# Regrouped layout for the residual rows, with matching router weights, norm weights and residual reads

A Trainium2 kernel in raw Bass, reviewed for correctness before it was run.

## The reference

~~~python
import math
import jax, jax.numpy as jnp
from jax import lax
import numpy as np
D_MODEL = 1024
BATCH = 1
SEQ = 256
DEPTH = 1
ATT_HEADS = 8
ATT_HEAD_DIM = 64
ATT_WIDTH = ATT_HEADS * ATT_HEAD_DIM
MOBA_BLOCK = 256
MOBA_TOPK = 3
MOBA_QBLOCK = 16
ROPE_THETA = 10000.0
HGRN_HEADS = 4
HGRN_KEY_DIM = 128
HGRN_VAL_DIM = 128
HGRN_FDIM = HGRN_HEADS * HGRN_KEY_DIM
HGRN_VDIM = HGRN_HEADS * HGRN_VAL_DIM
HGRN_CHUNK = 64
N_EXPERTS = 32
TOP_K = 4
D_EXPERT = 1024
SWIGLU_LIMIT = 7.0
SWIGLU_ALPHA = 1.702
MOE_BLOCK = 128
RMS_EPS = 1e-6
NEG = -1e30
IN_WIDTHS = [ATT_WIDTH, ATT_WIDTH, ATT_WIDTH,
             HGRN_FDIM, HGRN_FDIM, HGRN_VDIM, HGRN_VDIM,
             D_MODEL, D_MODEL]
D_IN = sum(IN_WIDTHS)
IN_SPLITS = list(np.cumsum(IN_WIDTHS)[:-1].tolist())
kernel_name = 'hybrid_moba_hgrn2_moe_block'
def rmsnorm(x, w):
    xf = x.astype(jnp.float32)
    y = xf * lax.rsqrt(jnp.mean(xf * xf, axis=-1, keepdims=True) + RMS_EPS)
    return (y * w.astype(jnp.float32)).astype(x.dtype)
def apply_rope(t, pos):
    dh = t.shape[-1]
    half = dh // 2
    inv = ROPE_THETA ** (-(jnp.arange(half, dtype=jnp.float32) * 2.0 / dh))
    ang = pos.astype(jnp.float32)[:, None] * inv[None, :]
    cos, sin = jnp.cos(ang), jnp.sin(ang)
    tf = t.astype(jnp.float32)
    t1, t2 = tf[..., :half], tf[..., half:]
    out = jnp.concatenate([t1 * cos - t2 * sin, t2 * cos + t1 * sin], axis=-1)
    return out.astype(t.dtype)
def moba_attention(q, k, v):
    B, H, S, Dh = q.shape
    nb = -(-S // MOBA_BLOCK)
    pad = nb * MOBA_BLOCK - S
    kp = jnp.pad(k, ((0, 0), (0, 0), (0, pad), (0, 0)))
    vp = jnp.pad(v, ((0, 0), (0, 0), (0, pad), (0, 0)))
    kb = kp.reshape(B, H, nb, MOBA_BLOCK, Dh)
    vb = vp.reshape(B, H, nb, MOBA_BLOCK, Dh)
    cnt = jnp.minimum(S - jnp.arange(nb) * MOBA_BLOCK, MOBA_BLOCK).astype(jnp.float32)
    kmean = kb.astype(jnp.float32).sum(axis=3) / cnt[None, None, :, None]
    k_sel = min(MOBA_TOPK, nb)
    scale = Dh ** -0.5
    bi = jnp.arange(B)[:, None, None, None]
    hi = jnp.arange(H)[None, :, None, None]
    def one_qblock(qi):
        q0 = qi * MOBA_QBLOCK
        qblk = lax.dynamic_slice_in_dim(q, q0, MOBA_QBLOCK, axis=2).astype(jnp.float32)
        cur = q0 // MOBA_BLOCK
        qpos = q0 + jnp.arange(MOBA_QBLOCK)
        gate = jnp.einsum('bhqd,bhnd->bhqn', qblk, kmean)
        gate = jnp.where(jnp.arange(nb)[None, None, None, :] < cur, gate, NEG)
        _, sel = lax.top_k(gate, k_sel)
        sel_ok = sel < cur
        ks = kb[bi, hi, sel]
        vs = vb[bi, hi, sel]
        s_sel = jnp.einsum('bhqd,bhqjkd->bhqjk', qblk, ks) * scale
        s_sel = jnp.where(sel_ok[..., None], s_sel, NEG).reshape(B, H, MOBA_QBLOCK, k_sel * MOBA_BLOCK)
        ko = lax.dynamic_slice_in_dim(kp, cur * MOBA_BLOCK, MOBA_BLOCK, axis=2)
        vo = lax.dynamic_slice_in_dim(vp, cur * MOBA_BLOCK, MOBA_BLOCK, axis=2)
        kpos = cur * MOBA_BLOCK + jnp.arange(MOBA_BLOCK)
        s_own = jnp.einsum('bhqd,bhkd->bhqk', qblk, ko) * scale
        s_own = jnp.where(kpos[None, :] <= qpos[:, None], s_own, NEG)
        p = jax.nn.softmax(jnp.concatenate([s_sel, s_own], axis=-1), axis=-1)
        p_sel = p[..., :k_sel * MOBA_BLOCK].reshape(B, H, MOBA_QBLOCK, k_sel, MOBA_BLOCK)
        p_own = p[..., k_sel * MOBA_BLOCK:]
        out = (jnp.einsum('bhqjk,bhqjkd->bhqd', p_sel, vs)
               + jnp.einsum('bhqk,bhkd->bhqd', p_own, vo))
        return out.astype(q.dtype)
    outs = lax.map(one_qblock, jnp.arange(S // MOBA_QBLOCK))
    return outs.transpose(1, 2, 0, 3, 4).reshape(B, H, S, Dh)
def hgrn2(q_in, f_in, i_in, g_in, lb, norm_w):
    B, S, _ = q_in.shape
    H, dk, dv, C = HGRN_HEADS, HGRN_KEY_DIM, HGRN_VAL_DIM, HGRN_CHUNK
    nc = S // C
    qf = jax.nn.silu(q_in.astype(jnp.float32))
    f = lb.astype(jnp.float32) + (1.0 - lb.astype(jnp.float32)) * jax.nn.sigmoid(f_in.astype(jnp.float32))
    logf = jnp.log(f)
    kf = 1.0 - f
    iv = i_in.astype(jnp.float32)
    def to_chunks(t, d):
        return t.reshape(B, nc, C, H, d).transpose(1, 0, 3, 2, 4)
    causal = jnp.tril(jnp.ones((C, C), dtype=bool))
    def step(state, xs):
        qc, kc, ic, lc = xs
        b = jnp.cumsum(lc, axis=2)
        diff = b[:, :, :, None, :] - b[:, :, None, :, :]
        decay = jnp.exp(jnp.where(causal[None, None, :, :, None], diff, -jnp.inf))
        attn = jnp.einsum('bhtd,bhsd,bhtsd->bhts', qc, kc, decay)
        o = (jnp.einsum('bhts,bhsv->bhtv', attn, ic)
             + jnp.einsum('bhtd,bhdv->bhtv', qc * jnp.exp(b), state))
        b_last = b[:, :, -1:, :]
        state = (jnp.exp(b_last[:, :, 0, :])[..., None] * state
                 + jnp.einsum('bhsd,bhsv->bhdv', kc * jnp.exp(b_last - b), ic))
        return state, o
    s0 = jnp.zeros((B, H, dk, dv), jnp.float32)
    _, o = lax.scan(step, s0, (to_chunks(qf, dk), to_chunks(kf, dk), to_chunks(iv, dv), to_chunks(logf, dk)))
    o = o.transpose(1, 0, 3, 2, 4).reshape(B, S, H, dv)
    o = o * lax.rsqrt(jnp.mean(o * o, axis=-1, keepdims=True) + RMS_EPS)
    o = o * norm_w.astype(jnp.float32).reshape(H, dv)
    o = o.reshape(B, S, H * dv) * jax.nn.silu(g_in.astype(jnp.float32))
    return o.astype(q_in.dtype)
def moe_ffn(h, router_w, router_b, w_gate_up, b_gate_up, w_down, b_down):
    B, S, D = h.shape
    T = B * S
    A = T * TOP_K
    hf = h.reshape(T, D)
    logits = (hf @ router_w).astype(jnp.float32) + router_b.astype(jnp.float32)
    top_v, top_e = lax.top_k(logits, TOP_K)
    top_w = jax.nn.softmax(top_v, axis=-1)
    e_flat = top_e.reshape(A)
    w_flat = top_w.reshape(A)
    tok_flat = jnp.repeat(jnp.arange(T, dtype=jnp.int32), TOP_K)
    order = jnp.argsort(e_flat)
    e_sorted = e_flat[order]
    counts = jnp.bincount(e_flat, length=N_EXPERTS)
    start = jnp.cumsum(counts) - counts
    padded = (counts + MOE_BLOCK - 1) // MOE_BLOCK * MOE_BLOCK
    pend = jnp.cumsum(padded)
    pstart = pend - padded
    dest = pstart[e_sorted] + (jnp.arange(A) - start[e_sorted])
    P = A + N_EXPERTS * MOE_BLOCK
    nblk = P // MOE_BLOCK
    row_tok = jnp.zeros((P,), jnp.int32).at[dest].set(tok_flat[order])
    row_w = jnp.zeros((P,), jnp.float32).at[dest].set(w_flat[order])
    blk_e = jnp.minimum(jnp.sum((jnp.arange(nblk) * MOE_BLOCK)[:, None] >= pend[None, :], axis=1), N_EXPERTS - 1)
    xg = hf[row_tok].reshape(nblk, MOE_BLOCK, D)
    def expert_block(args):
        xb, e = args
        gu = xb @ w_gate_up[e] + b_gate_up[e]
        gate = jnp.minimum(gu[:, 0::2], SWIGLU_LIMIT)
        up = jnp.clip(gu[:, 1::2], -SWIGLU_LIMIT, SWIGLU_LIMIT)
        glu = gate * jax.nn.sigmoid(gate * SWIGLU_ALPHA)
        return ((up + 1.0) * glu) @ w_down[e] + b_down[e]
    yg = lax.map(expert_block, (xg, blk_e)).reshape(P, D)
    out = jnp.zeros((T, D), jnp.float32).at[row_tok].add(yg.astype(jnp.float32) * row_w[:, None])
    return out.astype(h.dtype).reshape(B, S, D)
def setup_inputs(seed: int = 0) -> dict:
    key = jax.random.key(seed)
    ks = jax.random.split(key, 16)
    f32 = jnp.float32
    nrm = lambda k, shape, s: jax.random.normal(k, shape, f32) * s
    return {
        'x': jax.random.normal(ks[0], (BATCH, SEQ, D_MODEL), f32),
        'norm1_w': 1.0 + nrm(ks[1], (DEPTH, D_MODEL), 0.02),
        'w_in': nrm(ks[2], (DEPTH, D_MODEL, D_IN), D_MODEL ** -0.5),
        'moba_up': nrm(ks[3], (DEPTH, ATT_WIDTH, D_MODEL), ATT_WIDTH ** -0.5),
        'hgrn_lb_logits': nrm(ks[4], (DEPTH + 1, HGRN_FDIM), 0.1),
        'hgrn_norm_w': 1.0 + nrm(ks[5], (DEPTH, HGRN_VDIM), 0.02),
        'hgrn_up': nrm(ks[6], (DEPTH, HGRN_VDIM, D_MODEL), HGRN_VDIM ** -0.5),
        'w_out': nrm(ks[7], (DEPTH, D_MODEL, D_MODEL), D_MODEL ** -0.5),
        'norm2_w': 1.0 + nrm(ks[8], (DEPTH, D_MODEL), 0.02),
        'router_w': nrm(ks[9], (DEPTH, D_MODEL, N_EXPERTS), D_MODEL ** -0.5),
        'router_b': nrm(ks[10], (DEPTH, N_EXPERTS), 0.01),
        'w_gate_up': nrm(ks[11], (DEPTH, N_EXPERTS, D_MODEL, 2 * D_EXPERT), D_MODEL ** -0.5),
        'b_gate_up': nrm(ks[12], (DEPTH, N_EXPERTS, 2 * D_EXPERT), 0.01),
        'w_down': nrm(ks[13], (DEPTH, N_EXPERTS, D_EXPERT, D_MODEL), D_EXPERT ** -0.5),
        'b_down': nrm(ks[14], (DEPTH, N_EXPERTS, D_MODEL), 0.01),
        'final_norm_w': 1.0 + nrm(ks[15], (D_MODEL,), 0.02),
    }
def reference(x, norm1_w, w_in, moba_up, hgrn_lb_logits, hgrn_norm_w, hgrn_up, w_out,
              norm2_w, router_w, router_b, w_gate_up, b_gate_up, w_down, b_down, final_norm_w):
    B, S, D = x.shape
    pos = jnp.arange(S, dtype=jnp.int32)
    lb_table = jnp.cumsum(jax.nn.softmax(hgrn_lb_logits.astype(jnp.float32), axis=0), axis=0)
    def heads(t):
        return t.reshape(B, S, ATT_HEADS, ATT_HEAD_DIM).transpose(0, 2, 1, 3)
    for l in range(DEPTH):
        h = rmsnorm(x, norm1_w[l])
        proj = h @ w_in[l]
        q_a, k_a, v_a, q_b, f_b, i_b, g_b, gate_a, gate_b = jnp.split(proj, IN_SPLITS, axis=-1)
        q_a = apply_rope(heads(q_a), pos)
        k_a = apply_rope(heads(k_a), pos)
        y_a = moba_attention(q_a, k_a, heads(v_a)).transpose(0, 2, 1, 3).reshape(B, S, ATT_WIDTH)
        y_b = hgrn2(q_b, f_b, i_b, g_b, lb_table[l], hgrn_norm_w[l])
        mixed = (jax.nn.sigmoid(gate_a) * (y_a @ moba_up[l])
                 + jax.nn.sigmoid(gate_b) * (y_b @ hgrn_up[l]))
        x = x + mixed @ w_out[l]
        h2 = rmsnorm(x, norm2_w[l])
        x = x + moe_ffn(h2, router_w[l], router_b[l], w_gate_up[l], b_gate_up[l], w_down[l], b_down[l])
    return rmsnorm(x, final_norm_w)
_drawn_inputs = setup_inputs
def setup_inputs(seed=0):
    import zlib
    import numpy as np
    out = dict(_drawn_inputs(seed))
    spreads = {}
    factors = {'hgrn_lb_logits': 3.13,
     'hgrn_norm_w': 2.697,
     'b_gate_up': 8.0,
     'b_down': 8.0,
     'final_norm_w': 2.867}
    for name, (base, spread) in spreads.items():
        noise = np.random.default_rng([zlib.crc32(name.encode()), seed]).standard_normal(out[name].shape)
        drawn = base * np.exp(spread * noise) if base else spread * noise
        out[name] = __import__('jax').numpy.asarray(drawn.astype(out[name].dtype))
    for name, factor in factors.items():
        out[name] = (out[name] * factor).astype(out[name].dtype)
    return out
~~~

## The kernel before

This version passed the check below.

Parts that the change does not touch are left out, as marked.

~~~python
import concourse.bass as bass
from concourse import mybir
from contextlib import ExitStack
F32 = mybir.dt.float32
F32R = mybir.dt.float32r
I32 = mybir.dt.int32
ALU = mybir.AluOpType
ACT = mybir.ActivationFunctionType
AX = mybir.AxisListType
P = 128
T = 256
TT = T // P
D = 1024
KD = D // P
HEADS, DH = 8, 64
GH, GK = 4, 128
CHUNK = 64
E = 32
TOPK = 4
CAP = 64
ROUNDS = T // CAP
DE = 1024
LIMIT, ALPHA = 7.0, 1.702
EPS = 1e-6
NEG = -1e30
BANKS = 8
SLOTS = 11
PAIRS = E // 2
SCALE = DH ** -0.5
GROUP = 512
RING = 3
QA, KA, VA, QB, FB, IB, GB, GA0, GA1, GB0, GB1 = range(11)
LEVELS = [6, 5, 4, 3, 2, 1, 0]
NMASK = 7
DIAG = 6
LOADS = [FB, QB, QA, KA, VA, IB, GB, GA0, GA1, GB0, GB1, "mu", "hu", "wo0", "wo1"]
GATES = [("g0", GB, 0), ("g1", GB, 1)] + [(f"ga{j}", GA0 + j // 2, j % 2) for j in range(4)] + \
    [(f"gb{j}", GB0 + j // 2, j % 2) for j in range(4)]
PIECES = [(FB, 1, "dve", ("C", 0), None), (QB, 0, "dve", ("C", 1), None), (QB, 1, "dve", ("B", 1), "f0")] + \
# ... lines 40 to 47 left out
AT_PIECE = {(p[0], p[1]): n for n, p in enumerate(PIECES)}
# ... lines 49 to 73 left out
OWN_BANK = {"wo00": 0, "wo10": 1, "wo01": 2, "x1T00": 3, "x1T10": 4, "x1T01": 5, "wo11": 0, "lg0": 1, "lg1": 3, "x1T11": 4,
            "pos0": 5, "pos1": 2, "all": 7, "wT": 6}
OWN_BANK.update({"hu0": 2, "hu1": 3, "mT0": 4, "hu2": 5, "mT1": 2, "hu3": 3, "mT2": 6, "mT3": 7})
UNITS = bank_units()
AT_UNIT = {name: n for n, (name, _) in enumerate(UNITS)}
BANK_OF = [OWN_BANK.get(name, n % BANKS) for n, (name, _) in enumerate(UNITS)]
BANK_USER = {UNITS[n][0]: [UNITS[m][0] for m in range(n) if BANK_OF[m] == BANK_OF[n]][-1:] for n in range(len(UNITS))}
# ... lines 81 to 95 left out
def hybrid_block(nc, A, out):
    ctx = ExitStack()
    with ctx:
        def sb(name, shape, dt=F32):
            return ctx.enter_context(nc.sbuf_tensor(name, shape, dt))
        def sem(name):
            return ctx.enter_context(nc.semaphore(name))
        with ExitStack() as early:
            def over(name, pages, dt=F32R):
                return early.enter_context(nc.sbuf_tensor(name, [P, 1024 * pages], dt))[:]
            mix_hi = over("mix_hi", 2)
            ya_hi, ya_lo = (mix_hi[:, 1024 * n:1024 * n + 1024].rearrange("p (k t) -> p k t", k=4) for n in range(2))
            mix_hi = mix_hi.rearrange("p (k t) -> p k t", k=KD)
            mix_lo = over("mix_lo", 2).rearrange("p (k t) -> p k t", k=KD)
            hT_lo = over("hT_lo", 2)
            o_hi, o_lo = (hT_lo[:, 1024 * n:1024 * n + 1024].rearrange("p (k t) -> p k t", k=4) for n in range(2))
            hT_lo = hT_lo.rearrange("p (k t) -> p k t", k=KD)
            over("skip_m6e", 2, F32)
            hi_b = over("hi_b", 4)
            hi_d = over("hi_d", 4)
            over("skip_s1", 4, F32)
            hi_c = over("hi_c", 4)
            over("skip_s12", 4, F32)
            hi_a = over("hi_a", 4)
            w_lo = [over(f"w_lo{s}", 4) for s in range(RING)]
            over("skip_s8", 4, F32)
            hT_hi = over("hT_hi", 2).rearrange("p (k t) -> p k t", k=KD)
            over("skip_b2", 1, F32)
            FRONT = early.enter_context(nc.sbuf_tensor("FRONT", [P, 512], F32))[:]
            MSK = early.enter_context(nc.sbuf_tensor("MSK", [P, 512], I32))[:, 0:NMASK * CHUNK]
            MSK = MSK.rearrange("p (m t) -> p m t", t=CHUNK)
        with ExitStack() as later:
            later.enter_context(nc.sbuf_tensor("skip_m0", [P, 1024 * 5], F32))
            bias_parts = later.enter_context(nc.sbuf_tensor("bias_parts", [P, 1024], F32R))[:]
            later.enter_context(nc.sbuf_tensor("skip_m6", [P, 1024 + 768], F32))
            pick = later.enter_context(nc.sbuf_tensor("pick", [P, 256], F32R))[:].rearrange("p (f g s) -> p f g s", f=2, g=2)
        M = sb("M", [P, 8 * 1024])
        W = sb("W", [P, SLOTS * 4096])
        S = W[:, 4096:9 * 4096].rearrange("p (s n) -> p s n", s=8)
        B = W[:, 10 * 4096:11 * 4096]
        XN = B.rearrange("p (t d) -> p t d", d=D)[:, 0:TT]
        X = sb("X", [P, TT, D])
        CST = sb("CST", [P, 512])
        ROWS = sb("ROWS", [32, P])
        COLS = sb("COLS", [P, 32])
        SMALL = sb("SMALL", [P, 672])
# ... lines 142 to 148 left out
        SF = W[:, 4096:9 * 4096]
# ... lines 150 to 155 left out
        PT = page(4, 3).rearrange("p (h c) -> p h c", h=HEADS)
        DD = [page(8), page(9)]
        KQ = [page(10), page(11)]
        KX = page(12)
        logf = page(3)
        AT = page(14).rearrange("p (g f t) -> p g f t", g=2 * GH, f=2)
        CT = page(15)[:, 0:512].rearrange("p (h t) -> p h t", h=GH)
# ... lines 163 to 165 left out
        QKT = mpage(0, 2).rearrange("p (a j t) -> p a j t", a=2, j=4)
        qT, kT = QKT[:, 0], QKT[:, 1]
        VI = mpage(2, 2).rearrange("p (a t n) -> p a t n", a=2, t=TT)
        va, ib = VI[:, 0], VI[:, 1]
        HT = mpage(4, 2).rearrange("p (k t) -> p k t", k=KD)
        HT1 = mpage(8, 2).rearrange("p (k t) -> p k t", k=KD)
        SM = mpage(6, 2)[:, 0:1536].rearrange("p (b c) -> p b c", b=4)
# ... lines 173 to 176 left out
        SELT = sb("SELT", [P, T])
        RW = SELT[:].rearrange("p (k e) -> p k e", k=KD)
        RB = SMALL[:, 640:640 + E]
        bias_raw = [mpage(6), mpage(1)]
        DN_B = mpage(6)[0:E, :]
# ... lines 182 to 184 left out
        FW = mpage(6)
        squares_junk = mpage(7)[:, 512:1024]
        hTe = mpage(0).rearrange("p (k s) -> p k s", k=KD)
        Y = mpage(1)
        gate, up = mpage(2)[:, 0:512], mpage(2)[:, 512:1024]
        sg, act = mpage(3)[:, 0:512], mpage(3)[:, 512:1024]
        OUT = mpage(2, 2).rearrange("p (t d) -> p t d", t=TT)
        out_junk = mpage(4)[:, 0:512]
        actT = [mpage(4)[:, 512 * b:512 * b + 512].rearrange("p (c s) -> p c s", c=4) for b in range(2)]
        selT = SELT[:]
        sel = mpage(7)[:, 0:256].rearrange("p (t s) -> p t s", t=TT)
        selw = mpage(7)[:, 256:512].rearrange("p (t s) -> p t s", t=TT)
        wT = mpage(7)[0:E, 512:768]
        def slots(n, count=1):
            at = (n + 1) % SLOTS
            return W[:, 4096 * at:4096 * (at + count)]
        def h3(ap):
            return ap.rearrange("p (h t) -> p h t", h=GH)
        n1w, n2c = COLS[:, 0:8], COLS[:, 20:28]
        lbrow0, lbrow1, hnw = COLS[:, 8:12], COLS[:, 12:16], COLS[:, 16:20]
        n2w = SMALL[:, 616:624]
        ss, rstd, eps = SMALL[:, 0:2], SMALL[:, 2:4], SMALL[:, 4:5]
        rroot = SMALL[:, 5:7]
        lb, oml, lbd = SMALL[:, 8:12], SMALL[:, 12:16], SMALL[:, 16:20]
        dec = SMALL[:, 20:28]
        mx = SMALL[:, 28:30]
        nmx, rsum, rinv = SMALL[:, 32:48], SMALL[:, 48:64], SMALL[:, 64:80]
        top8 = SMALL[:, 80:96].rearrange("p (t c) -> p t c", t=TT)
        cgt, need, nm4, wsum, wrec = (SMALL[:, 96 + 2 * j:98 + 2 * j] for j in range(5))
        CM = SMALL[:, 110:111]
        ssp = SMALL[:, 111:115].rearrange("p (t n) -> p t n", t=TT)
        ssb = SMALL[:, 115:117]
        lg = SMALL[:, 128:192].rearrange("p (t c) -> p t c", t=TT)
# ... lines 218 to 223 left out
        CMI = sb("CMI", [1, 1], I32)
# ... lines 225 to 230 left out
        def mixed_chunk(mix, j):
            return mix[:, 4 * (j // 2):4 * (j // 2) + 4, P * (j % 2):P * (j % 2) + P]
        def raw_part(what, j, lo=False):
            s, kn = LOADS.index(what) % RING, 4 if what in ("mu", "hu") else KD
            whole = w_lo[s].rearrange("p (k n) -> p k n", k=kn) if lo else (wr4 if kn == 4 else wr8)[s]
            return whole[:, :, 256 * j:256 * j + 256]
        PS = [ctx.enter_context(nc.psum_tensor(f"PS{b}", [P, 512], F32)) for b in range(BANKS)]
# ... lines 238 to 253 left out
        pool_ready, at_moved, at_ready = sem("pool_ready"), sem("at_moved"), sem("at_ready")
        eps_ready, root_ready, xn_ready = sem("eps_ready"), sem("root_ready"), sem("xn_ready")
        f_ready, logf_ready, sgq_ready = sem("f_ready"), sem("logf_ready"), sem("sgq_ready")
        dec_in_ready, dec_ready = sem("dec_in_ready"), sem("dec_ready")
        lb_in_ready, lb_ready = sem("lb_in_ready"), sem("lb_ready")
        diff_ready, decay_ready, kq_ready, kx_ready, qk_ready = (
            sem(n) for n in ("diff_ready", "decay_ready", "kq_ready", "kx_ready", "qk_ready"))
        q_roped, k_roped = sem("q_roped"), sem("k_roped")
        dx_ready, dx_exp, mix_step = sem("dx_ready"), sem("dx_exp"), sem("mix_step")
        round_moved, fin_step = sem("round_moved"), sem("fin_step")
        smax_ready, exp_ready, prob_ready = sem("smax_ready"), sem("exp_ready"), sem("prob_ready")
        osq_ready, rms_ready, sig_ready, yb_ready = (
            sem(n) for n in ("osq_ready", "rms_ready", "sig_ready", "yb_ready"))
        root2_ready, rstd2_ready, xn2_ready = sem("root2_ready"), sem("rstd2_ready"), sem("xn2_ready")
        first_sel_ready = sem("first_sel_ready")
        lgmax_ready, lgexp_ready, mask_ready, wts_ready, rounds_ready = (
            sem(n) for n in ("lgmax_ready", "lgexp_ready", "mask_ready", "wts_ready", "rounds_ready"))
        weighted, root3_ready, rstd_ready, out_ready, out_stored, last_y_ready = (
            sem(n) for n in ("weighted", "root3_ready", "rstd_ready", "out_ready", "out_stored", "last_y_ready"))
        squared = [sem(f"squared{n}") for n in range(2)]
        ident_loaded = sem("ident_loaded")
        hi_ready, lo_ready = sem("hi_ready"), {"dve": sem("lo_ready_dve"), "pool": sem("lo_ready_pool")}
        hT_hi_ready, hT_lo_ready = sem("hT_hi_ready"), sem("hT_lo_ready")
        mix_hi_ready = sem("mix_hi_ready")
# ... lines 278 to 327 left out
        def _(sp):
# ... lines 329 to 333 left out
            def load_unit(e, j, m):
                sp.dma_start(slots(ring(j, m), 2), unit_src(e, m)).then_inc(slot_loaded[m], 16)
            for n, what in enumerate(LOADS):
                if what == GB1:
                    load(0, 0, 8)
                if what == "wo0":
                    filled(sp, "ya1")
                    load(0, 0, 1)
                if what == "wo1":
                    load(0, 0, 9)
                    sp.wait_ge(yb_ready, 1)
                    load(0, 0, 3)
                if n >= RING:
                    filled(sp, last_unit[LOADS[n - RING]])
                s = n % RING
                dst = wr4[s] if what in ("mu", "hu") else wr8[s]
                if n == 0:
                    sp.dma_start(dst[:, :, 0:256], load_src[what][:, :, 0:256]).then_inc(first_loaded, 16)
                    sp.dma_start(dst[:, :, 256:512], load_src[what][:, :, 256:512]).then_inc(w_loaded[s], 16)
                else:
                    sp.dma_start(dst, load_src[what]).then_inc(w_loaded[s], 16)
                if n == 1:
                    sp.dma_start(CST[:, 128:512], A["cst"][:, 128:512]).then_inc(cst_loaded, 16)
# ... lines 357 to 423 left out
        @block.gpsimd
        def _(pool):
            st = Steps(pool, pool_step)
            st.did(nc.gpsimd.memset(reset, 1.0))
            st.settle()
            nc.gpsimd.memset(reset.rearrange("p (c t) -> p c t", t=CHUNK)[:, :, 0:1], 0.0).then_inc(pool_ready, 1)
            nc.gpsimd.memset(page(14), 0.0).then_inc(pool_ready, 1)
            pool.wait_ge(cst_loaded, 32)
            for raw, units, done in ((qraw, "qa", q_roped), (kraw, "ka", k_roped)):
                for tt in range(TT):
                    wait_drained(pool, f"{units}{tt}")
                    r4 = raw[:, 512 * tt:512 * tt + 512].rearrange("p (h f c) -> p h f c", h=HEADS, f=2)
                    t1 = rt1[:, 512 * tt:512 * tt + 512].rearrange("p (h f c) -> p h f c", h=HEADS, f=2)
                    t2 = rt2[:, 512 * tt:512 * tt + 512].rearrange("p (h f c) -> p h f c", h=HEADS, f=2)
                    cs = rcos[:, tt, :].unsqueeze(1).to_broadcast([P, HEADS, 32])
                    sn = rsin[:, tt, :].unsqueeze(1).to_broadcast([P, HEADS, 32])
                    st.settle()
                    for f in range(2):
                        nc.gpsimd.tensor_tensor(t1[:, :, f, :], r4[:, :, f, :], cs, ALU.mult)
                        ins = nc.gpsimd.tensor_tensor(t2[:, :, f, :], r4[:, :, 1 - f, :], sn, ALU.mult)
                    st.did(ins)
                    st.settle()
                    nc.gpsimd.tensor_tensor(r4[:, :, 0, :], t1[:, :, 0, :], t2[:, :, 0, :], ALU.subtract)
                    st.did(nc.gpsimd.tensor_tensor(r4[:, :, 1, :], t1[:, :, 1, :], t2[:, :, 1, :], ALU.add), done)
            pool.wait_ge(k_roped, TT)
            pool.wait_ge(at_moved, 1)
            nc.gpsimd.memset(AT[CHUNK:P, :, 0, :], 0.0).then_inc(at_ready, 1)
        @block.scalar
        def _(se):
            st = Steps(se, act_step)
            for r0, n, name in ((0, 8, "norm1_w"), (8, 8, "hgrn_lb_logits"), (16, 4, "hgrn_norm_w"), (20, 8, "norm2_w")):
                se.dma_start(ROWS[r0:r0 + n, :], A[name].rearrange("a (r c) -> (a r) c", c=P)).then_inc(small_loaded, 16)
            with nc.allow_non_contiguous_dma(reason="16-byte pieces, once"):
                se.dma_start(n2w.rearrange("p (u k) -> p u k", k=4),
                             A["norm2_w"].rearrange("l (u p k) -> p (l u) k", p=P, k=4)).then_inc(n2w_loaded, 16)
            def root(dst, src, scale):
                return nc.scalar.activation(dst, src, ACT.Sqrt, bias=eps, scale=scale)
            se.wait_ge(eps_ready, 1)
            st.did(nc.scalar.activation(ssb[:, 0:1], eps, ACT.Sqrt))
            for tt in range(TT):
                se.wait_ge(x_loaded[tt], 16)
                st.did(nc.scalar.activation(XN[:, tt, :], X[:, tt, :], ACT.Square, accum_out=ss[:, tt:tt + 1]))
                st.settle()
                st.did(root(rroot[:, tt:tt + 1], ss[:, tt:tt + 1], 1.0 / D), root_ready)
            se.wait_ge(lb_in_ready, 1)
            st.did(nc.scalar.activation(lbd, lbd, ACT.Exp), lb_ready)
            def copy_out(name, dst, src=None):
                filled(se, name)
                st.did(nc.scalar.copy(dst, bank(name)[:] if src is None else src), drained_by["act"])
            def round_hi(what, j):
# ... lines 474 to 478 left out
                st.did(nc.scalar.copy(hi_part(PIECES[n][3]), raw_part(what, j)), hi_ready)
            wait_drained(se, "rows")
            for tt in range(TT):
                filled(se, f"xT{tt}1")
# ... lines 483 to 551 left out
            def exps(h):
# ... lines 553 to 556 left out
                st.did(nc.scalar.activation(s[:, 128:384], s[:, 128:384], ACT.Exp, bias=nmx[:, 2 * h + 1:2 * h + 2],
                                            scale=SCALE, accum_out=rsum[:, 2 * h + 1:2 * h + 2]), exp_ready)
            def transposed_out(u, dst):
                for j in range(2):
                    copy_out(f"{u}{j}", dst[:, 2 * j:2 * j + 2, :].rearrange("p a t -> p (a t)"))
# ... lines 562 to 567 left out
            for j in range(2):
                filled(se, f"o{j}")
                nc.scalar.activation(sq[:, 512 * j:512 * j + 512], bank(f"o{j}")[:], ACT.Square).then_inc(osq_ready, 1)
                st.did(nc.scalar.copy(oT[:, 512 * j:512 * j + 512], bank(f"o{j}")[:]), drained_by["act"])
            transposed_out("qT", qT)
# ... lines 573 to 581 left out
                if h:
                    probs_out(h - 2)
                    probs_out(h - 1)
                gate_out(4 + h // 2)
            for j in range(2):
                filled(se, f"ms{j}")
                st.did(root(rms[:, 512 * j:512 * j + 512], bank(f"ms{j}")[:], 1.0 / GK), drained_by["act"])
            probs_out(6)
            probs_out(7)
            for dst, src in ((RW, A["router_w"].rearrange("l (k p) e -> p (l k) e", p=P)),
                             (RB, A["router_b"].to_broadcast([P, E]))):
                se.dma_start(dst, src).then_inc(router_loaded, 16)
            st.did(nc.scalar.activation(sq[:], gT[:], ACT.Sigmoid), sig_ready)
            st.did(nc.scalar.activation(ga, ga, ACT.Sigmoid), sig_ready)
            gate_out(8)
            for j in range(2):
                round_hi("mu", j)
            for j in range(2):
                filled(se, f"ya{j}")
# ... lines 601 to 617 left out
            for j in range(2):
                round_hi("wo1", j)
            filled(se, "hu3")
            b_gu = A["b_gate_up"][0].rearrange("e (f n) -> f e n", f=2)
            for x in range(4):
                se.dma_start(bias_raw[0][E * x:E * x + E, :], b_gu[0]).then_inc(bias_loaded, 16)
            def squares(tt, n):
                c = slice(512 * n, 512 * n + 512)
                wait_drained(se, f"wo{tt}{n}")
                st.did(nc.scalar.activation(squares_junk, X[:, tt, c], ACT.Square, accum_out=ssp[:, tt, n:n + 1]))
                st.settle()
                if n == 0:
                    st.did(nc.scalar.activation(ssb[:, tt:tt + 1], ssp[:, tt, 0:1], ACT.Identity, bias=eps, scale=1.0 / D))
                else:
                    st.did(nc.scalar.activation(rroot[:, tt:tt + 1], ssp[:, tt, 1:2], ACT.Sqrt,
                                                bias=ssb[:, tt:tt + 1], scale=1.0 / D), root2_ready)
            def turned_out(tt):
                copy_out(f"x1T{tt}0", HT[:, 0:4, P * tt:P * tt + P], bank(f"x1T{tt}0")[:].rearrange("p (k t) -> p k t", k=4))
            squares(0, 0)
# ... lines 637 to 661 left out
            def drain_y(i, b):
                se.wait_ge(y_filled, i + 1)
                rows = slice(64 * b, 64 * b + 64)
                nc.scalar.copy(Y[rows, 0:512], multi[0:64, :])
                nc.scalar.copy(Y[rows, 512:1024], multi[64:128, :]).then_inc(y_ready, 1)
            def pair(p, last=False):
                expert(p * 2, 0)
                se.wait_ge(selT_filled, p + 1)
# ... lines 670 to 679 left out
            with se.Fori(0, E // 2 - 1) as p:
                pair(p)
            se.dma_start(FW, A["final_norm_w"].unsqueeze(0).to_broadcast([P, D])).then_inc(fw_loaded, 16)
            pair(E // 2 - 1, last=True)
            with se.If(most > CAP):
# ... lines 685 to 690 left out
            for tt in range(TT):
                se.wait_ge(moe_done, tt + 1)
                for n in range(2):
                    if n == 1:
                        se.wait_ge(weighted, tt + 1)
                    nc.scalar.activation(out_junk, acc[tt][n][:], ACT.Square,
                                         accum_out=ssp[:, tt, n:n + 1]).then_inc(squared[n], 1)
                    se.wait_ge(squared[n], tt + 1)
                    if n == 0:
# ... lines 700 to 710 left out
        def _(ve):
            st = Steps(ve, dve_step)
            v = nc.vector
            def drain(name, ins):
                st.did(ins, drained_by["dve"])
            st.did(v.memset(eps, EPS), eps_ready)
            def unit_norm(tt):
                ve.wait_ge(root_ready, tt + 1)
                st.did(v.reciprocal(rstd[:, tt:tt + 1], rroot[:, tt:tt + 1]))
                st.settle()
                st.did(v.tensor_scalar(XN[:, tt, :], X[:, tt, :], rstd[:, tt:tt + 1], None, ALU.mult), xn_ready)
            unit_norm(0)
            filled(ve, "rows")
            drain("rows", v.tensor_copy(COLS[:, 0:28], bank("rows")[:, 0:28]))
            st.settle()
            lbm = SMALL[:, 600:604]
            st.did(v.tensor_tensor(lbm, lbrow0, lbrow1, ALU.max))
            st.settle()
            st.did(v.tensor_tensor(lbrow0, lbrow0, lbm, ALU.subtract))
            st.did(v.tensor_tensor(lbrow1, lbrow1, lbm, ALU.subtract))
            st.settle()
            st.did(v.tensor_tensor(lbd, lbrow1, lbrow0, ALU.subtract), lb_in_ready)
            unit_norm(1)
            def weighted_T(name, tt, j, w, dst):
                filled(ve, name)
                drain(name, v.tensor_tensor(dst[:, 4 * j:4 * j + 4, P * tt:P * tt + P],
                                            bank(name)[:].rearrange("p (k t) -> p k t", k=4),
                                            w[:, 4 * j:4 * j + 4].unsqueeze(2).to_broadcast([P, 4, P]), ALU.mult))
            for tt in range(TT):
                weighted_T(f"xT{tt}0", tt, 0, n1w, HT1)
            def lo(what, j):
                form_lo(ve, v.tensor_tensor, what, j)
# ... lines 743 to 798 left out
            def cross_differences():
                b3, dx = h3(bcum), h3(KX)
                C = CHUNK
                st.did(v.tensor_tensor(dx[:, :, C:2 * C], b3[:, :, 2 * C - 1:2 * C].to_broadcast([P, GH, C]),
                                       b3[:, :, C:2 * C], ALU.subtract), dx_ready)
            def cross_factors():
                kx, kq, k3, q3 = (h3(a) for a in (KX, KQ[0], kf, qs))
                dx = h3(KX)
                C = CHUNK
# ... lines 808 to 916 left out
            def mixed_lo(j):
                ve.wait_ge(mix_hi_ready, j + 1)
                drain(f"mT{j}", v.tensor_tensor(mixed_chunk(mix_lo, j), turned_mix(j), mixed_chunk(mix_hi, j), ALU.subtract))
            ve.wait_ge(sig_ready, 3)
            mix(0)
# ... lines 922 to 924 left out
            mixed_lo(0)
            mix(2)
            mixed_lo(1)
            mix(3)
            mixed_lo(2)
            mixed_lo(3)
            def residual(tt, n):
                name = f"wo{tt}{n}"
                filled(ve, name)
                xs = X[:, tt, 512 * n:512 * n + 512]
                drain(name, v.tensor_tensor(xs, bank(name)[:], xs, ALU.add))
            def turned_in(tt):
                filled(ve, f"x1T{tt}1")
                drain(f"x1T{tt}1", v.tensor_copy(HT[:, 4:8, P * tt:P * tt + P],
                                                 bank(f"x1T{tt}1")[:].rearrange("p (k t) -> p k t", k=4)))
            def chosen(tt):
                ve.wait_ge(root2_ready, tt + 1)
                st.did(v.reciprocal(rstd[:, tt:tt + 1], rroot[:, tt:tt + 1]), rstd2_ready)
                st.settle()
                filled(ve, f"lg{tt}")
                lt, g, q = lg[:, tt, :], gt[:, tt, :], eq[:, tt, :]
                drain(f"lg{tt}", v.scalar_tensor_tensor(out=lt, in0=bank(f"lg{tt}")[:, 0:E], scalar=rstd[:, tt:tt + 1], in1=RB,
                                                        op0=ALU.mult, op1=ALU.add))
                st.settle()
                st.did(v.max(top8[:, tt, :], lt))
                st.settle()
                v4 = top8[:, tt, TOPK - 1:TOPK].to_broadcast([P, E])
                st.did(v.tensor_tensor(q, lt, v4, ALU.is_equal))
                st.did(v.tensor_tensor(g, lt, v4, ALU.is_gt))
# ... lines 954 to 961 left out
                st.settle()
                st.did(v.tensor_tensor(mask[:, tt, :], g, q, ALU.add), mask_ready)
            def first_places(tt):
                filled(ve, f"pos{tt}")
                st.settle()
                drain(f"pos{tt}", v.scalar_tensor_tensor(out=posm[:, tt, :], in0=bank(f"pos{tt}")[:, 0:E], scalar=1.0,
                                                         in1=mask[:, tt, :], op0=ALU.add, op1=ALU.mult))
                st.settle()
                for f in range(2):
                    ins = v.tensor_scalar(sel[:, tt, CAP * f:CAP * f + CAP], iota[:, 0:CAP], posm[:, tt, f:f + 1],
                                          rstd[:, tt:tt + 1], ALU.is_equal, ALU.mult)
                st.did(ins, sel_ready if tt else first_sel_ready)
            lo("wo1", 0)
            lo("wo1", 1)
            ve.wait_ge(router_loaded, 32)
            st.did(v.tensor_tensor(RW, RW, n2c.unsqueeze(2).to_broadcast([P, KD, E]), ALU.mult), router_ready)
            residual(0, 0)
            residual(1, 0)
            residual(0, 1)
            turned_in(0)
            chosen(0)
            residual(1, 1)
            turned_in(1)
            first_places(0)
            chosen(1)
# ... lines 987 to 1011 left out
            def activate(i, half):
# ... lines 1013 to 1018 left out
                v.scalar_tensor_tensor(out=up[:, c], in0=up[:, c], scalar=1.0, in1=gate[:, c],
                                       op0=ALU.add, op1=ALU.mult).then_inc(up_ready, 1)
                ve.wait_ge(up_ready, i * 2 + half + 1)
                ve.wait_ge(sigm_ready, i * 2 + half + 1)
# ... lines 1023 to 1025 left out
            def drain_actT(i, b):
                ve.wait_ge(actT_filled, i + 1)
                v.tensor_copy(actT[b], (gu[1] if b else multi)[:].rearrange("p (c s) -> p c s", c=4)).then_inc(actT_ready, 1)
            def pair(p, e, last=False):
                activate(p * 2, 0)
                select_weighted(e)
# ... lines 1032 to 1072 left out
            with ve.If(most > CAP):
                with ve.Fori(1, ROUNDS) as r:
                    with ve.If(most > r * CAP):
                        v.tensor_scalar(posm, posm, -float(CAP), None, ALU.add).then_inc(round_moved, 1)
                        bias_selector(0)
                        ve.wait_ge(round_moved, r)
# ... lines 1079 to 1103 left out
        def _(pe):
            mm, tr = nc.tensor.matmul, nc.tensor.transpose
            n_unit = [0]
            def claim(name):
                for user in BANK_USER[name]:
                    wait_drained(pe, user)
                return bank(name)
            def begin(name):
                assert UNITS[n_unit[0]][0] == name, (name, UNITS[n_unit[0]])
                return claim(name)
            def end(ins, name=None):
                assert name is None or UNITS[n_unit[0]][0] == name, (name, UNITS[n_unit[0]])
                ins.then_inc(bank_filled, 1)
# ... lines 1117 to 1122 left out
                    pe.wait_ge(w_loaded[n % RING], 16 * (n // RING + 1))
                return wr4[n % RING] if what in ("mu", "hu") else wr8[n % RING]
            def transposed(name, tt, j):
                ps = begin(name)
                for a in range(4):
                    k = 4 * j + a
                    ins = tr(ps[:, P * a:P * a + P], XN[:, tt, P * k:P * k + P], ident)
                end(ins)
            pe.wait_ge(ident_loaded, 16)
            pe.wait_ge(small_loaded, 64)
            end(tr(begin("rows")[:, 0:28], ROWS[0:28, :], ident[0:28, 0:28]))
            for tt in range(TT):
                pe.wait_ge(xn_ready, tt + 1)
                for j in range(2):
                    transposed(f"xT{tt}{j}", tt, j)
            ps, w = begin("f0"), weights(FB, "f0")
            for tt in range(TT):
                for j in range(2):
                    wait_drained(pe, f"xT{tt}{j}")
                for a in range(2):
                    for k in range(KD):
                        ins = mm(ps[:, T * a + P * tt:T * a + P * tt + P], w[:, k, P * a:P * a + P],
                                 HT1[:, k, P * tt:P * tt + P], start=(k == 0), stop=(k == KD - 1))
            end(ins)
            def wait_lo(what, j):
                who, n = lo_done(what, j)
                pe.wait_ge(lo_ready[who], n)
            def split_T(name, what, j):
# ... lines 1151 to 1163 left out
                end(ins)
            def split(name, what, tt, hi=hT_hi, lo=hT_lo, lo_there=(hT_lo_ready, 1), kn=KD, half=0):
                ps = begin(name)
                last = AT_PIECE[what, 2 * half + 1]
# ... lines 1168 to 1186 left out
            def level(name):
# ... lines 1188 to 1198 left out
                C = CHUNK
# ... lines 1200 to 1357 left out
            def high1(ps, tt):
                pe.wait_ge(hi_ready, n + 1)
                for k in range(KD):
                    mm(ps[:].rearrange("p (j n) -> p j n", j=2), mix_hi[:, k, P * tt:P * tt + P], w1_h[:, k],
                       start=(k == 0), stop=False)
            def rest1(ps, tt):
                wait_lo("wo1", 1)
                for k in range(KD):
                    mm(ps[:], mix_hi[:, k, P * tt:P * tt + P], w1_l[:, k, :], start=False, stop=False)
            def low1(ps, tt):
                for k in range(KD):
                    ins = mm(ps[:].rearrange("p (j n) -> p j n", j=2), mix_lo[:, k, P * tt:P * tt + P], w1_h[:, k],
                             start=False, stop=(k == KD - 1))
                end(ins, f"wo{tt}1")
            def turned_x1(tt, half):
                ps = claim(f"x1T{tt}{half}")
                wait_drained(pe, f"wo{tt}{half}")
                for a in range(4):
                    c = 512 * half + P * a
                    ins = tr(ps[:, P * a:P * a + P], X[:, tt, c:c + P], ident)
                end(ins, f"x1T{tt}{half}")
            def logits(tt, half):
                ps = claim(f"lg{tt}") if half == 0 else bank(f"lg{tt}")
                wait_drained(pe, f"x1T{tt}{half}")
                for k in range(4 * half, 4 * half + 4):
                    ins = mm(ps[:, 0:E], HT[:, k, P * tt:P * tt + P], RW[:, k, :], start=(k == 0), stop=(k == KD - 1))
                if half:
                    end(ins, f"lg{tt}")
            def places(tt):
                ps = claim(f"pos{tt}")
                if tt:
                    mm(ps[:, 0:E], ones, mask[:, 0, :], start=True, stop=False)
                pe.wait_ge(mask_ready, tt + 1)
                end(mm(ps[:, 0:E], ucum, mask[:, tt, :], start=(tt == 0), stop=True), f"pos{tt}")
            def hidden(tt, k):
                return X[:, tt, 512 * (k // 4) + k % 4:512 * (k // 4) + 512:4]
            def first_gather(tt, part):
                for a in range(4):
                    ins = mm((multi if part else gath)[:, P * a:P * a + P], hidden(tt, 4 * part + a), sel[:, tt, :],
                             start=(tt == 0 and a == 0), stop=(tt == 1), skip_group_check=True)
                return ins
            ps = claim("wo01")
            high1(ps, 0)
            turned_x1(0, 0)
            rest1(ps, 0)
# ... lines 1403 to 1407 left out
            rest1(ps, 1)
            pe.wait_ge(router_ready, 1)
            logits(0, 0)
            logits(0, 1)
# ... lines 1412 to 1418 left out
            logits(1, 1)
            pe.wait_ge(first_sel_ready, 1)
            first_gather(0, 0)
            first_gather(0, 1)
# ... lines 1423 to 1450 left out
            def arrived(at, m):
# ... lines 1452 to 1455 left out
                elif isinstance(r, int):
                    if by_slots(j, m - 1, True):
                        pe.wait_ge(slot_loaded[m], 16 * odd_loads(m, True, j + 1))
                else:
                    pe.wait_ge(slot_loaded[m], r * (16 * PAIRS) + 16 * (odd_loads(m, True) - PAIRS + j + 1))
                return slot
            def gate_rows(half, g):
# ... lines 1463 to 1499 left out
            def act_T(i, b):
# ... lines 1501 to 1507 left out
                ins.then_inc(actT_filled, 1)
            def down(at, i, m, b, between=False, final=False):
                pe.wait_ge(actT_ready, i + 1)
                if b and not final:
                    pe.wait_ge(y_ready, i + 1)
                dst = gu[0] if final else multi
                for kh in range(2):
# ... lines 1515 to 1517 left out
                    for k in range(4):
                        if final and k >= 2 and (kh, k) != (0, 3):
                            pe.wait_ge(part_loaded[kh * (k - 1)], 16)
                        for n in range(2):
                            ins = mm(dst[64 * n:64 * n + 64, :], actT[b][:, k, 64 * kh:64 * kh + 64],
                                     dn_slot[slot][:, k, 512 * n:512 * n + 512],
                                     start=(kh == 0 and k == 0), stop=(kh == 1 and k == 3))
# ... lines 1525 to 1527 left out
            def start_acc(n):
                if n == 0:
                    wait_drained(pe, "wT")
                    pe.wait_ge(moe_small_loaded, 16)
                tt, half = n // 2, n % 2
                mm(acc[tt][half][:], wT[:, P * tt:P * tt + P], DN_B[:, 512 * half:512 * half + 512],
                   start=True, stop=True, skip_group_check=True)
            def add_residual():
                for tt in range(TT):
                    for n in range(2):
                        mm(acc[tt][n][:], ident, X[:, tt, 512 * n:512 * n + 512], start=False, stop=True,
                           skip_group_check=True)
            def pair(r, j, last=False, residual=False, final=False):
                at, p, first = (r, j), r * PAIRS + j, j == 0
                i = p * 2
                opening = first and isinstance(r, int)
                pe.wait_ge(hTe_ready, 1 if opening else p * 2 + 2)
                gate_up(at, i, 0, 0, opening)
                def selector_T():
                    pe.wait_ge(selw_ready, p + 1)
                    for tt in range(TT):
                        ins = tr(gath[:, P * tt:P * tt + P], selw[:, tt, :], ident)
                    ins.then_inc(selT_filled, 1)
                def first_sums(s):
# ... lines 1552 to 1598 left out
_INS = ['x', 'norm1_w', 'w_in', 'moba_up', 'hgrn_lb_logits', 'hgrn_norm_w', 'hgrn_up', 'w_out', 'norm2_w', 'router_w',
# ... lines 1600 to 1624 left out
def kernel(**inputs):
# ... lines 1626 to 1632 left out
    for name, a in [(n, _np.ascontiguousarray(inputs[n])) for n in _INS] + [("cst", cst), ("lmask", lmask)]:
        arrays[f"in_{name}_dram"] = a
        args[name] = nc.dram_tensor(f"in_{name}_dram", a.shape, _mybir.dt.from_np(a.dtype), kind="ExternalInput").ap()
    out = nc.dram_tensor("out_0_dram", (1, T, D), F32, kind="ExternalOutput").ap()
# ... lines 1637 to 1640 left out
~~~

## The change

The residual rows in `X` are put once into the column order that the expert weights use, so each 128-column group that the gather matmuls need becomes contiguous and `hidden` no longer reads with a step of four. The otherwise idle Pool engine does this after norm 1, through one spare page, and the two token tiles change places in `X` on the way. The router weight is loaded in the same grouping and scaled by `n2w`, so the second copy of `norm2_w` in `ROWS` and `COLS` goes away. The residual add and the final add of `X` into the accumulators read through a view that restores the natural column order.

~~~diff
--- before.py
+++ after.py
@@ -119,9 +119,9 @@
             hi_a = over("hi_a", 4)
             w_lo = [over(f"w_lo{s}", 4) for s in range(RING)]
             over("skip_s8", 4, F32)
             hT_hi = over("hT_hi", 2).rearrange("p (k t) -> p k t", k=KD)
-            over("skip_b2", 1, F32)
+            x_spare = over("x_spare", 1, F32)
             FRONT = early.enter_context(nc.sbuf_tensor("FRONT", [P, 512], F32))[:]
             MSK = early.enter_context(nc.sbuf_tensor("MSK", [P, 512], I32))[:, 0:NMASK * CHUNK]
             MSK = MSK.rearrange("p (m t) -> p m t", t=CHUNK)
         with ExitStack() as later:
@@ -199,9 +199,13 @@
             at = (n + 1) % SLOTS
             return W[:, 4096 * at:4096 * (at + count)]
         def h3(ap):
             return ap.rearrange("p (h t) -> p h t", h=GH)
-        n1w, n2c = COLS[:, 0:8], COLS[:, 20:28]
+        def rows_of(tt):
+            return X[:, 1 - tt, :]
+        def half_rows(tt, half):
+            return rows_of(tt)[:, 512 * half:512 * half + 512].rearrange("p (k q) -> p q k", k=4)
+        n1w = COLS[:, 0:8]
         lbrow0, lbrow1, hnw = COLS[:, 8:12], COLS[:, 12:16], COLS[:, 16:20]
         n2w = SMALL[:, 616:624]
         ss, rstd, eps = SMALL[:, 0:2], SMALL[:, 2:4], SMALL[:, 4:5]
         rroot = SMALL[:, 5:7]
@@ -264,9 +268,9 @@
         smax_ready, exp_ready, prob_ready = sem("smax_ready"), sem("exp_ready"), sem("prob_ready")
         osq_ready, rms_ready, sig_ready, yb_ready = (
             sem(n) for n in ("osq_ready", "rms_ready", "sig_ready", "yb_ready"))
         root2_ready, rstd2_ready, xn2_ready = sem("root2_ready"), sem("rstd2_ready"), sem("xn2_ready")
-        first_sel_ready = sem("first_sel_ready")
+        first_sel_ready, x_regrouped = sem("first_sel_ready"), sem("x_regrouped")
         lgmax_ready, lgexp_ready, mask_ready, wts_ready, rounds_ready = (
             sem(n) for n in ("lgmax_ready", "lgexp_ready", "mask_ready", "wts_ready", "rounds_ready"))
         weighted, root3_ready, rstd_ready, out_ready, out_stored, last_y_ready = (
             sem(n) for n in ("weighted", "root3_ready", "rstd_ready", "out_ready", "out_stored", "last_y_ready"))
@@ -339,8 +343,9 @@
                 if what == "wo0":
                     filled(sp, "ya1")
                     load(0, 0, 1)
                 if what == "wo1":
+                    sp.wait_ge(x_regrouped, 1)
                     load(0, 0, 9)
                     sp.wait_ge(yb_ready, 1)
                     load(0, 0, 3)
                 if n >= RING:
@@ -447,12 +452,24 @@
                     st.did(nc.gpsimd.tensor_tensor(r4[:, :, 1, :], t1[:, :, 1, :], t2[:, :, 1, :], ALU.add), done)
             pool.wait_ge(k_roped, TT)
             pool.wait_ge(at_moved, 1)
             nc.gpsimd.memset(AT[CHUNK:P, :, 0, :], 0.0).then_inc(at_ready, 1)
+            def regroup(to, x):
+                for half in range(2):
+                    c = slice(512 * half, 512 * half + 512)
+                    ins = nc.gpsimd.tensor_copy(to[:, c].rearrange("p (k q) -> p q k", k=4),
+                                                x[:, c].rearrange("p (q k) -> p q k", k=4))
+                return ins
+            pool.wait_ge(xn_ready, TT)
+            st.did(regroup(x_spare, X[:, 0, :]))
+            st.settle()
+            st.did(regroup(rows_of(1), X[:, 1, :]))
+            st.settle()
+            nc.gpsimd.tensor_copy(rows_of(0), x_spare).then_inc(x_regrouped, 1)
         @block.scalar
         def _(se):
             st = Steps(se, act_step)
-            for r0, n, name in ((0, 8, "norm1_w"), (8, 8, "hgrn_lb_logits"), (16, 4, "hgrn_norm_w"), (20, 8, "norm2_w")):
+            for r0, n, name in ((0, 8, "norm1_w"), (8, 8, "hgrn_lb_logits"), (16, 4, "hgrn_norm_w")):
                 se.dma_start(ROWS[r0:r0 + n, :], A[name].rearrange("a (r c) -> (a r) c", c=P)).then_inc(small_loaded, 16)
             with nc.allow_non_contiguous_dma(reason="16-byte pieces, once"):
                 se.dma_start(n2w.rearrange("p (u k) -> p u k", k=4),
                              A["norm2_w"].rearrange("l (u p k) -> p (l u) k", p=P, k=4)).then_inc(n2w_loaded, 16)
@@ -587,9 +604,9 @@
                 filled(se, f"ms{j}")
                 st.did(root(rms[:, 512 * j:512 * j + 512], bank(f"ms{j}")[:], 1.0 / GK), drained_by["act"])
             probs_out(6)
             probs_out(7)
-            for dst, src in ((RW, A["router_w"].rearrange("l (k p) e -> p (l k) e", p=P)),
+            for dst, src in ((RW.rearrange("p (u k) e -> p u k e", k=4), A["router_w"].rearrange("l (u p k) e -> p (l u) k e", p=P, k=4)),
                              (RB, A["router_b"].to_broadcast([P, E]))):
                 se.dma_start(dst, src).then_inc(router_loaded, 16)
             st.did(nc.scalar.activation(sq[:], gT[:], ACT.Sigmoid), sig_ready)
             st.did(nc.scalar.activation(ga, ga, ACT.Sigmoid), sig_ready)
@@ -623,9 +640,9 @@
                 se.dma_start(bias_raw[0][E * x:E * x + E, :], b_gu[0]).then_inc(bias_loaded, 16)
             def squares(tt, n):
                 c = slice(512 * n, 512 * n + 512)
                 wait_drained(se, f"wo{tt}{n}")
-                st.did(nc.scalar.activation(squares_junk, X[:, tt, c], ACT.Square, accum_out=ssp[:, tt, n:n + 1]))
+                st.did(nc.scalar.activation(squares_junk, rows_of(tt)[:, c], ACT.Square, accum_out=ssp[:, tt, n:n + 1]))
                 st.settle()
                 if n == 0:
                     st.did(nc.scalar.activation(ssb[:, tt:tt + 1], ssp[:, tt, 0:1], ACT.Identity, bias=eps, scale=1.0 / D))
                 else:
@@ -720,9 +737,9 @@
                 st.settle()
                 st.did(v.tensor_scalar(XN[:, tt, :], X[:, tt, :], rstd[:, tt:tt + 1], None, ALU.mult), xn_ready)
             unit_norm(0)
             filled(ve, "rows")
-            drain("rows", v.tensor_copy(COLS[:, 0:28], bank("rows")[:, 0:28]))
+            drain("rows", v.tensor_copy(COLS[:, 0:20], bank("rows")[:, 0:20]))
             st.settle()
             lbm = SMALL[:, 600:604]
             st.did(v.tensor_tensor(lbm, lbrow0, lbrow1, ALU.max))
             st.settle()
@@ -930,10 +947,10 @@
             mixed_lo(3)
             def residual(tt, n):
                 name = f"wo{tt}{n}"
                 filled(ve, name)
-                xs = X[:, tt, 512 * n:512 * n + 512]
-                drain(name, v.tensor_tensor(xs, bank(name)[:], xs, ALU.add))
+                xs = half_rows(tt, n)
+                drain(name, v.tensor_tensor(xs, bank(name)[:].rearrange("p (q k) -> p q k", k=4), xs, ALU.add))
             def turned_in(tt):
                 filled(ve, f"x1T{tt}1")
                 drain(f"x1T{tt}1", v.tensor_copy(HT[:, 4:8, P * tt:P * tt + P],
                                                  bank(f"x1T{tt}1")[:].rearrange("p (k t) -> p k t", k=4)))
@@ -973,9 +990,11 @@
                 st.did(ins, sel_ready if tt else first_sel_ready)
             lo("wo1", 0)
             lo("wo1", 1)
             ve.wait_ge(router_loaded, 32)
-            st.did(v.tensor_tensor(RW, RW, n2c.unsqueeze(2).to_broadcast([P, KD, E]), ALU.mult), router_ready)
+            ve.wait_ge(n2w_loaded, 16)
+            st.did(v.tensor_tensor(RW, RW, n2w.unsqueeze(2).to_broadcast([P, KD, E]), ALU.mult), router_ready)
+            ve.wait_ge(x_regrouped, 1)
             residual(0, 0)
             residual(1, 0)
             residual(0, 1)
             turned_in(0)
@@ -1128,10 +1147,10 @@
                     k = 4 * j + a
                     ins = tr(ps[:, P * a:P * a + P], XN[:, tt, P * k:P * k + P], ident)
                 end(ins)
             pe.wait_ge(ident_loaded, 16)
-            pe.wait_ge(small_loaded, 64)
-            end(tr(begin("rows")[:, 0:28], ROWS[0:28, :], ident[0:28, 0:28]))
+            pe.wait_ge(small_loaded, 48)
+            end(tr(begin("rows")[:, 0:20], ROWS[0:20, :], ident[0:20, 0:20]))
             for tt in range(TT):
                 pe.wait_ge(xn_ready, tt + 1)
                 for j in range(2):
                     transposed(f"xT{tt}{j}", tt, j)
@@ -1373,9 +1392,9 @@
                 ps = claim(f"x1T{tt}{half}")
                 wait_drained(pe, f"wo{tt}{half}")
                 for a in range(4):
                     c = 512 * half + P * a
-                    ins = tr(ps[:, P * a:P * a + P], X[:, tt, c:c + P], ident)
+                    ins = tr(ps[:, P * a:P * a + P], rows_of(tt)[:, c:c + P], ident)
                 end(ins, f"x1T{tt}{half}")
             def logits(tt, half):
                 ps = claim(f"lg{tt}") if half == 0 else bank(f"lg{tt}")
                 wait_drained(pe, f"x1T{tt}{half}")
@@ -1389,9 +1408,9 @@
                     mm(ps[:, 0:E], ones, mask[:, 0, :], start=True, stop=False)
                 pe.wait_ge(mask_ready, tt + 1)
                 end(mm(ps[:, 0:E], ucum, mask[:, tt, :], start=(tt == 0), stop=True), f"pos{tt}")
             def hidden(tt, k):
-                return X[:, tt, 512 * (k // 4) + k % 4:512 * (k // 4) + 512:4]
+                return rows_of(tt)[:, P * k:P * k + P]
             def first_gather(tt, part):
                 for a in range(4):
                     ins = mm((multi if part else gath)[:, P * a:P * a + P], hidden(tt, 4 * part + a), sel[:, tt, :],
                              start=(tt == 0 and a == 0), stop=(tt == 1), skip_group_check=True)
@@ -1534,9 +1553,9 @@
                    start=True, stop=True, skip_group_check=True)
             def add_residual():
                 for tt in range(TT):
                     for n in range(2):
-                        mm(acc[tt][n][:], ident, X[:, tt, 512 * n:512 * n + 512], start=False, stop=True,
+                        mm(acc[tt][n][:].rearrange("p (q k) -> p q k", k=4), ident, half_rows(tt, n), start=False, stop=True,
                            skip_group_check=True)
             def pair(r, j, last=False, residual=False, final=False):
                 at, p, first = (r, j), r * PAIRS + j, j == 0
                 i = p * 2
~~~

## The check

The check is the build for the chip, then a run in the instruction-level simulator with its race detector on. The run must end, and the outputs must be finite and agree with the reference within bounds. The ways it can end:

A. it passes
B. a data race: two accesses to the same memory (SBUF, PSUM or DRAM) that nothing orders, a PSUM bank conflict among them
C. a semaphore race: a wait that different increments can meet, or an increment or clear that is not ordered with a wait and can change what the wait sees
D. deadlock or hang: instructions wait on each other for ever, whether the build finds the cycle, the simulator stops, or the run times out
E. NaN or inf turns up in an output or on the way
F. wrong values: finite, but they differ from the reference by more than the check allows
G. a read of memory that was never written or still holds another tile's data, or an access out of bounds
H. the build refuses the kernel: no space, an operand or instruction that the hardware rules do not allow, or a check of the builder such as low-precision accumulation
I. the chip stops the program with an error

## The review, before the run

**Rotation of X.** `regroup(x_spare, X[:, 0, :])`, `regroup(rows_of(1), X[:, 1, :])` and the last copy into `rows_of(0)` are separated by `st.did` and `st.settle()`.
- `rows_of(1)` is `X[:, 0, :]`, overwritten only after its contents are in `x_spare`. `rows_of(0)` is `X[:, 1, :]`, overwritten only after the second regroup has read it.
- Each regroup is two instructions with the increment on the second, the same habit as the rope code that already passed.
- Both halves are copied, so no word of `x_spare` is unwritten.

**Earlier readers of X.** ACT squares `X`, then `root_ready`, then DVE `unit_norm`, then `xn_ready`. Pool waits `xn_ready` ≥ 2, and there are two increments. The load of `X` is ordered through the same chain.

**Later readers.** DVE waits `x_regrouped` before `residual(0, 0)`. ACT `squares` and PE `turned_x1` wait for the `wo` drains. `first_gather` follows `first_sel_ready`. All come after the rotation.

**The spare page.** M is pages 0–7 and W is 8–51. `hT_hi` takes 48–49, `x_spare` is 50, `FRONT` and `MSK` share 51.
- `XN` is only pages 48–49, so it does not overlap.
- `slots(9)` is index 10 of W, pages 48–51. `load(0, 0, 9)` would overwrite `x_spare`, and the new `sp.wait_ge(x_regrouped, 1)` covers that. `slots(8)` is index 9 and does not touch it.
- The old name `skip_b2` leaves open that a part not shown uses page 50. Rope scratch would be safe, because Pool itself waits `k_roped`. The scan's `reset` would be safe if the scans precede `at_moved`, as the dataflow suggests. Raw q or k would race with the later transposes. This is the place that deserves the least trust.

**Deadlock.** Pool needs `k_roped`, `at_moved` and `xn_ready`. SP already waited for `yb_ready` two lines later, and that depends on the HGRN output that uses `AT` after `at_ready`. The new wait adds only five Pool copies behind `at_ready`, and none of them needs `wo1`. No cycle is visible.

**Counts.** `small_loaded` now has three DMAs, 48, and PE waits 48. `n2w_loaded` has one DMA, 16. `router_loaded` still has two, 32. `x_regrouped` has one increment and two waiters for 1.

**Column order.** `regroup` puts column 4q+k of a half at 128k+q.
- `half_rows` views that as (q, k), and the bank is viewed as (q k). Column 4q+k therefore meets itself in `residual` and in `add_residual`.
- `turned_x1` gives partition q, group 4·half+a, which is row 512·half+4q+a. `RW` loaded with `(u p k)` and `n2w` with the same split agree.
- `hidden(tt, k)` as `P * k` to `P * k + P` holds the same columns as the old step-4 slice.
- `squares` sums over a half, so order inside it does not matter.
- Tile indices go through `rows_of` at every changed use.

**Narrowed rows.** `lbrow0`, `lbrow1` and `hnw` end at column 20, and the transpose and copy both stop at 20. The only visible use of `n2c` is replaced.

**Legality.** The router DMA has four dimensions, but (k, e) is 128 contiguous floats in DRAM and the destination is contiguous, so it should fold to three; a small build risk remains. The `add_residual` matmul has output and moving operand both [P, 128, 4], 512 columns in one bank, with an inner step of 128 elements. A stepped moving operand is slow at most. As the Trainium skill's PSUM page states, GpSimd cannot touch PSUM; the Pool copies are SBUF to SBUF only.

**PSUM.** `residual` still reads one bank per unit, released by the same `drain`. `add_residual` still covers all 512 columns with `start=False`.

**Numerics.** Router sums run in another fp32 order. That moves logits by roughly 1e-6, far below a likely gap between fourth and fifth place.

Chances: A 82, B 7, C 1, D 2, E 1, F 3, G 1, H 3, I 0.

Forecast: A.

## The result

The version failed with a data race.

~~~text
RaceCondition: Serialization hazard (Pool instruction with Q7 core 0 writing SBUF partitions 64-79 then Pool instruction with Q7 core 4 writing SBUF partitions 64-79): the earlier instruction is Pool instruction #33 and engine Pool is only synchronized with Pool instructions through #32 when the current instruction issues; two Q7 cores both reading, or both writing, the same 16 SBUF partitions at the same time can corrupt data and hang the Pool engine (seen on trn2 hardware). Make the Pool engine wait for the earlier instruction's completion before it issues the current one.
Earlier instruction:
I-1406 :  PL Memset wait:S[at_moved]>=1 out=[dt.float32@W_set+2902016:[[45056, 64], [128, 8], [1, 64]]] mode=Const constant=0  update:S[at_ready]++1
Current instruction:
I-1408 :  PL TensorCopy wait:S[xn_ready]>=2 out=[dt.float32@x_spare_set:[[1024, 128], [1, 128], [128, 4]]] in=[dt.float32@X_set:[[2048, 128], [1, 512]]] 
~~~

## The repair

A later version passed the same check. Against the failing version:

~~~diff
--- before.py
+++ after.py
@@ -453,18 +453,19 @@
             pool.wait_ge(k_roped, TT)
             pool.wait_ge(at_moved, 1)
             nc.gpsimd.memset(AT[CHUNK:P, :, 0, :], 0.0).then_inc(at_ready, 1)
             def regroup(to, x):
                 for half in range(2):
                     c = slice(512 * half, 512 * half + 512)
                     ins = nc.gpsimd.tensor_copy(to[:, c].rearrange("p (k q) -> p q k", k=4),
                                                 x[:, c].rearrange("p (q k) -> p q k", k=4))
                 return ins
+            pool.wait_ge(at_ready, 1)
             pool.wait_ge(xn_ready, TT)
             st.did(regroup(x_spare, X[:, 0, :]))
             st.settle()
             st.did(regroup(rows_of(1), X[:, 1, :]))
             st.settle()
             nc.gpsimd.tensor_copy(rows_of(0), x_spare).then_inc(x_regrouped, 1)
         @block.scalar
         def _(se):
             st = Steps(se, act_step)
~~~

## Why

The fault lies between two neighbouring Pool instructions. The old last one is `nc.gpsimd.memset(AT[CHUNK:P, :, 0, :], 0.0).then_inc(at_ready, 1)`, which covers only partitions 64 to 127. The change puts `pool.wait_ge(xn_ready, TT)` and `st.did(regroup(x_spare, X[:, 0, :]))` behind it, and these copies cover all 128 partitions.

The tool's message names both. The memset is the earlier instruction. The current one writes `x_spare_set` at offset 0 and reads `X_set` at offset 0 with 512 columns. That is the first copy of the first `regroup`, with `half` equal to 0.

The Pool engine is eight cores with 16 partitions each. The message gives partitions 64-79 to core 0 in the memset and to core 4 in the copy. So the split is counted from the first partition of each instruction. By the same count the memset keeps cores 0 to 3 busy with 64 partitions and leaves cores 4 to 7 without work.

Nothing holds the copy back. The Trainium skill's GPSIMD page says that a core begins the next Pool instruction when its own share is done, and that, apart from what an instruction's own implementation does, nothing synchronises the cores; it asks for a wait on the producer's completion semaphore. Core 4 can therefore begin writing partitions 64-79 while core 0 still clears them.

None of the Pool waits before or after the memset covers it:
- `pool.wait_ge(k_roped, TT)` and `pool.wait_ge(at_moved, 1)` stand before it. The first agrees with the message's "only synchronized with Pool instructions through #32".
- `pool.wait_ge(xn_ready, TT)` waits for DVE's first norm, which says nothing of the memset.
- No `st.settle()` stands between the memset and the first copy. The memset is not passed through `st.did` either; its only visible completion signal is `at_ready`.

The bytes do not overlap. The message's offset, 2902016 = 64 × 45056 + 18432, puts the cleared region at column 18432 of `W`. The overlay list puts `x_spare` 50 pages in, which is column 43008 of `W` if the overlay starts where `M` starts. The hazard is two cores writing the same 16 partitions at one time, not two values in one place.

The version before was clean at this point because the memset was the last instruction in the Pool block, and the `k_roped` wait stood before it. The rope instructions before it start at partition 0 and span all 128, so among them each core stays on its own partitions. The same holds among the five new copies.

The repair adds one line, `pool.wait_ge(at_ready, 1)`, before the first copy. `at_ready` is raised by the memset itself on completion, so the copy now issues after core 0 has finished. This is a real ordering and not a way round the check. It adds no wait cycle, since the increment comes from an earlier instruction of the same engine. The rest of the diff is context, and the repaired version passed.

The evidence does not settle how long the two writes would overlap in time. It also does not show whether the copy would have damaged any value.

## On a chip

Possibly: the tool message says that two cores both writing the same 16 partitions can corrupt data and hang the Pool engine, "seen on trn2 hardware". The skill's GPSIMD page supports the missing order between cores, but its measured harm is a stale read, so the write-write harm rests on the message alone.

## The review in hindsight

The review ordered the new copies among themselves and against other engines, but never against the Pool instruction just above them. The Deadlock step says "The new wait adds only five Pool copies behind `at_ready`, and none of them needs `wo1`." That is sound for the question of a cycle, but no step then asks whether the copies wait for the memset's completion or only follow it in program order. No line of the changed version makes Pool wait for `at_ready`.

The "Rotation of X" step has the same gap. It credits `st.did` and `st.settle()` between the moves and does not ask what separates the first move from the memset.

The code showed the missing wait before any run, though the split counted from each instruction's first partition is plain only in the message; the skill's GPSIMD page can be read as a fixed split. `AT[CHUNK:P, :, 0, :]` starts at partition 64, the next Pool instruction starts at 0, and only `pool.wait_ge(xn_ready, TT)` stands between them. The skill's GPSIMD page warns that consecutive Pool instructions are no barrier between cores.

The distrust went to byte overlap on the spare page, which the run did not report. B was given 7, for that other reason.

## What to carry to other kernels

When a change appends work to the Pool engine, look at the earlier Pool instructions whose completion has not been waited for, the one just before it first, and compare the start partitions. If they differ and the ranges, both read or both written, share partitions, different cores can serve the same 16 partitions, and an ordering after the earlier instruction's own completion is needed even where the two share no byte. Program order on Pool does not stand in for it, nor does a wait on another engine's semaphore whose increment is not itself ordered after that completion. Code that was last in an engine's block may have no order towards a successor because it never had one.
